# A change to a kernel

A Trainium2 kernel in raw Bass. Each change is traced through the code before it is run; then its result is given, and at the end why.

## The inputs

From the reference program:

~~~python
D_MODEL = 1024
BATCH = 1
SEQ = 256
DEPTH = 2
GRID_W = 64
CTX_LEN = 256
HEAD_DIM = 64
N_Q_HEADS = 12
N_KV_HEADS = 4
Q_PER_KV = N_Q_HEADS // N_KV_HEADS
ATTN_WIDTH = N_Q_HEADS * HEAD_DIM
KV_WIDTH = N_KV_HEADS * HEAD_DIM
N_FOURIER_GROUPS = 4
FOURIER_GROUP_DIM = 64
FOURIER_WIDTH = N_FOURIER_GROUPS * FOURIER_GROUP_DIM
MIX_WIDTH = ATTN_WIDTH + FOURIER_WIDTH
EVEN_IN_WIDTH = ATTN_WIDTH + 2 * KV_WIDTH + FOURIER_WIDTH
EVEN_SPLITS = (ATTN_WIDTH, ATTN_WIDTH + KV_WIDTH, ATTN_WIDTH + 2 * KV_WIDTH)
CONV_WIDTH = D_MODEL
CONV_K = 3
D_FF = 2816
N_EXPERTS = 8
TOP_K = 2
D_EXPERT = 3584
Q_BLOCK = 128
ROPE_THETA = 10000.0
ROPE_AXIS_DIM = HEAD_DIM // 2
NORM_EPS = 1e-6
N_EVEN = (DEPTH + 1) // 2
N_ODD = DEPTH // 2
kernel_name = 'hybrid_fourier_gqa_shortconv_moe_dit'
_drawn_inputs = setup_inputs
def setup_inputs(seed: int = 0) -> dict:
    key = jax.random.key(seed)
    ks = jax.random.split(key, 21)
    D = D_MODEL
    f32 = jnp.float32
    return {
        'x': jax.random.normal(ks[0], (BATCH, SEQ, D), f32),
        'c': jax.random.normal(ks[1], (BATCH, D), f32),
        'ctx': jax.random.normal(ks[2], (BATCH, CTX_LEN, D), f32),
        'c_ctx': jax.random.normal(ks[3], (D,), f32),
        'ada_w': _normal(ks[4], (DEPTH, D, 6 * D), D),
        'ada_b': 0.02 * jax.random.normal(ks[5], (DEPTH, 6 * D), f32),
        'norm_w': 1.0 + 0.05 * jax.random.normal(ks[6], (DEPTH, 4, D), f32),
        'e_w_in': _normal(ks[7], (N_EVEN, D, EVEN_IN_WIDTH), D),
        'e_q_gain': 1.0 + 0.05 * jax.random.normal(ks[8], (N_EVEN, HEAD_DIM), f32),
        'e_k_gain': 1.0 + 0.05 * jax.random.normal(ks[9], (N_EVEN, HEAD_DIM), f32),
        'e_w_out': _normal(ks[10], (N_EVEN, MIX_WIDTH, D), MIX_WIDTH),
        'e_ffn_gate': _normal(ks[11], (N_EVEN, D, D_FF), D),
        'e_ffn_up': _normal(ks[12], (N_EVEN, D, D_FF), D),
        'e_ffn_down': _normal(ks[13], (N_EVEN, D_FF, D), D_FF),
        'o_w_in': _normal(ks[14], (N_ODD, D, 3 * CONV_WIDTH), D),
        'o_conv_w': _normal(ks[15], (N_ODD, CONV_K, CONV_WIDTH), CONV_K),
        'o_w_out': _normal(ks[16], (N_ODD, CONV_WIDTH, D), CONV_WIDTH),
        'o_router': _normal(ks[17], (N_ODD, D, N_EXPERTS), D),
        'o_exp_gate': _normal(ks[18], (N_ODD, N_EXPERTS, D, D_EXPERT), D),
        'o_exp_up': _normal(ks[19], (N_ODD, N_EXPERTS, D, D_EXPERT), D),
        'o_exp_down': _normal(ks[20], (N_ODD, N_EXPERTS, D_EXPERT, D), D_EXPERT),
    }
def setup_inputs(seed=0):
    import zlib
    import numpy as np
    out = dict(_drawn_inputs(seed))
    spreads = {}
    factors = {'e_q_gain': 3.7, 'e_k_gain': 2.891}
    for name, (base, spread) in spreads.items():
        noise = np.random.default_rng([zlib.crc32(name.encode()), seed]).standard_normal(out[name].shape)
        drawn = base * np.exp(spread * noise) if base else spread * noise
        out[name] = jnp.asarray(drawn.astype(out[name].dtype))
    for name, factor in factors.items():
        out[name] = (out[name] * factor).astype(out[name].dtype)
    return out
~~~

## The kernel

This version passes the check below. Parts that the changes do not touch are left out, as marked.

~~~python
from contextlib import ExitStack
import numpy as np
import concourse.bass as bass
from concourse import mybir
P = 128
D = 1024
KD = D // P
SEQ = 256
TB = SEQ // P
CTX = 256
NKB = (SEQ + CTX) // P
HD = 64
NQ, NKV = 12, 4
PAIRS = NQ // 2
AW, KW, FW = NQ * HD, NKV * HD, 256
FG = 64
GRID_W = 64
D_FF = 2816
NF = D_FF // P
E = 8
DE = 3584
NFE = DE // P
EPS = 1e-6
SCALE = HD ** -0.5
RING = 7
# ... lines 26 to 40 stand in the diff
ALU = mybir.AluOpType
ACT = mybir.ActivationFunctionType
AX = mybir.AxisListType.X
ADA1_FROM = 3
def stream_order():
    order = [("mod", 0), ("mod", 2), ("win", 0), ("mod", 1), ("mod", 3), ("win", 1), ("win", 2)]
    ada0 = [("ada0", s, h) for s in range(4) for h in range(2)]
    ada1 = [("ada1", s, h) for s in range(6) for h in range(2)]
    order += ada0[:6] + [("wout", j) for j in range(2)] + ada0[6:]
    for u in range(NF // 2):
        order.append(("gu", u))
        if u >= ADA1_FROM:
            order += ada1[u - ADA1_FROM:u - ADA1_FROM + 1] if u < ADA1_FROM + 6 else []
    order += [("down", j) for j in range(-(-NF // 4))]
    for j in range(6):
        order += [("owin", j), ada1[6 + j]]
    order += [("owout", j) for j in range(2)]
    return order
ORDER = stream_order()
AT = {what: n for n, what in enumerate(ORDER)}
BASE = len(ORDER)
GU_UNITS = NFE // 2
PER_EXPERT = GU_UNITS + NFE // 4
UNITS = BASE + E * PER_EXPERT
assert len(WIDTHS) <= 8
HALF = UNIT // 2
HALVES = 2 * PER_EXPERT
HOME = [0, 1, 2, 3, 4, 5, 6, 7, 8, 9, 10, 11, 12, 13, 14, 15,
        0, 1, 2, 3, 6, 7, 8, 9, 10, 11, 12, 13, 14, 15, 4, 5,
        6, 7, 8, 9, 10, 11, 12, 13, 14, 15]
HOMES = max(HOME) + 1
STAYS = [HOME.count(h) for h in range(HOMES)]
STAY = [HOME[:p].count(HOME[p]) for p in range(HALVES)]
LAST_HOME = HOME[HALVES - 1]
BY_HALVES = [u for u in range(PER_EXPERT) if HOME[2 * u] >= 2 * RING or u in (2 * RING // 2 + 1, PER_EXPERT - 2)]
def signals(p):
    return p % 2 == 0 or p // 2 in BY_HALVES
LANDS = [sum(HOME[p] == h and signals(p) for p in range(HALVES)) for h in range(HOMES)]
LAND = [sum(HOME[q] == HOME[p] and signals(q) for q in range(p)) for p in range(HALVES)]
RETURNED = 96
assert len(HOME) == HALVES and HOME[:2 * RING] == list(range(2 * RING))
def ring_slot(home):
    return (BASE + home // 2) % RING
def base_units(s):
    return (BASE - s + RING - 1) // RING
# ... lines 86 to 92 stand in the diff
        def sb(name, shape, dt=F32):
            return ctx.enter_context(nc.sbuf_tensor(name, shape, dt))
        def sem(name):
            return ctx.enter_context(nc.semaphore(name))
        ring = sb("ring", [P, RING, UNIT])
        x = sb("x", [P, TB, D])
        hT = sb("hT", [P, KD, SEQ])
        xn = sb("xn", [P, TB, D])
        aT = sb("aT", [P, NFE * SEQ])
        hTe = sb("hTe", [P, KD, SEQ])
        wide_acc = sb("acc", [P, 8 * D])
        acc = wide_acc[:, 0:6 * D]
        gg = wide_acc[:, 6 * D:8 * D].rearrange("p (i d) -> p i d", i=2)
        vec = sb("vec", [P, V_END])
        cst = sb("cst", [P, C_END])
        silu_c = sb("silu_c", [P, KD, 2])
        ab = sb("ab", [P, 5, 2, KD])
        mods0 = sb("mods0", [P, 2, KD, 2])
        stat = sb("stat", [P, 128])
        eps = sb("eps", [P, 1])
        widths_at = sb("widths_at", [1, 1], I32)
        row_of = sb("row_of", [P, TB * 2])
        row_at = sb("row_at", [P, TB * 2], I32)
        token_at = sb("token_at", [P, 2, E], I32)
        rows_store = nc.dram_tensor("rows_store", (SEQ, D), F32).ap()
        y_store = nc.dram_tensor("y_store", (SEQ * E, D), F32).ap()
        slot_table = nc.dram_tensor("slot_table", (SEQ * E, 2), F32).ap()
        ps = ctx.enter_context(nc.psum_tensor("ps", [P, 8, BANK], F32))
# ... lines 121 to 159 left out
        before, beats = acc[:, 5632:5760], acc[:, 5760:5888]
# ... lines 161 to 195 left out
        sel_ok, gather_ps, hTe_act, hTe_dve = (
            sem(n) for n in ("sel_ok", "gather_ps", "hTe_act", "hTe_dve"))
        e_ps, e_silu, e_a, eT_ps, eT_ok, selT_ok, ye_ps, ye_act, ye_dve = (
            sem(n) for n in ("e_ps", "e_silu", "e_a", "eT_ps", "eT_ok", "selT_ok", "ye_ps", "ye_act", "ye_dve"))
# ... lines 200 to 224 left out
        def result(width, b):
            if WIDTHS.index(width) < WIDE:
# ... lines 227 to 249 left out
        def _(sp):
# ... lines 251 to 276 left out
            for p in range(HALVES):
# ... lines 278 to 280 left out
                elif home < 2 * RING:
                    sp.wait_ge(used[ring_slot(home)], base_units(ring_slot(home)))
                elif home == 2 * RING:
# ... lines 284 to 306 left out
        def _(pool):
# ... lines 308 to 328 left out
            pool.wait_ge(table_empty, 16)
            pool.memset(zeros, 0.0).then_inc(pchain, 1)
            pool.wait_ge(pchain, 4)
            pool.wait_ge(gu_ps, NF)
            pool.dma_start(y_store.rearrange("(p r) d -> p r d", p=P),
                           zeros.unsqueeze(1).to_broadcast([P, SEQ * E // P, D])).then_inc(y_zero, 16)
            pool.wait_ge(x_ok, 4 * TB)
            for i in range(2):
                pool.dma_start(gg[:, i, :], norm_w[4 + 2 * i + 1:4 + 2 * i + 2, :].to_broadcast([P, D])).then_inc(rows_in, 16)
            pool.wait_ge(red_ps, 13)
            pool.dma_start(ramp, late[:, 0:257]).then_inc(late_in, 16)
            pool.dma_start(acc[:, 5632:5888], late[:, 257:513]).then_inc(late_in, 16)
            pool.wait_ge(xn_ok, 5 * TB)
            pool.dma_start(rows_store.rearrange("(b p) d -> p b d", p=P), xn[:, :, :]).then_inc(rows_out_s, 16)
            pool.wait_ge(table_empty, 16)
            pool.wait_ge(entries_ok, 1)
            for b in range(TB):
                for j in range(2):
                    pool.indirect_dma_start(
                        out=slot_table, in_=entry[:, b, j, :], in_offset=None,
                        out_offset=bass.IndirectOffsetOnAxis(ap=row_at[:, 2 * b + j:2 * b + j + 1], axis=0),
                    ).then_inc(table_s, 16)
            pool.wait_ge(table_s, 16 * 2 * TB)
            by_slot = slot_table.rearrange("(s e) w -> s (e w)", e=E)
            def load_list(o):
                s0, n = LAYOUTS[o]
# ... lines 355 to 364 stand in the diff
            pool.wait_ge(rows_out_s, 16)
            def fetch_rows(e):
                if e == 1:
                    pool.wait_ge(rows_free, 1)
                pool.wait_ge(gather_ps, 4 * e)
                for b in range(TB):
                    pool.indirect_dma_start(
                        out=xn[:, b, :], out_offset=None, in_=rows_store,
# ... lines 373 to 379 stand in the diff
            def fetch_results(dst, j, back):
                for b in range(TB):
                    pool.indirect_dma_start(
                        out=dst[:, b, :], out_offset=None, in_=y_store,
                        in_offset=bass.IndirectOffsetOnAxis(ap=row_at[:, 2 * b + j:2 * b + j + 1], axis=0),
                    ).then_inc(back, 16)
            pool.wait_ge(gather_ps, 4 * E)
            pool.wait_ge(returned, RETURNED * E)
            fetch_results(y_sum, 0, y_back)
            pool.wait_ge(e_ps, E * GU_UNITS)
            fetch_results(y_more, 1, y_more_back)
        @block.scalar
        def _(act):
            links = [0]
            def link(ins):
                links[0] += 1
                ins.then_inc(achain, 1)
                act.wait_ge(achain, links[0])
            def rms(src, junk, st, n):
                link(act.activation(junk, src, ACT.Square, accum_out=st[0]))
                act.activation(st[1], st[0], ACT.Sqrt, bias=eps[:, 0:1], scale=1.0 / n).then_inc(root, 1)
            act.wait_ge(small_in, 32)
            act.activation(silu_c[:, :, :], vec[:, V_C:V_C + 2 * KD].rearrange("p (k v) -> p k v", v=2),
                           ACT.Silu).then_inc(silu_ok, 1)
            act.wait_ge(eps_ok, 1)
            act.wait_ge(x_in_s, 16)
# ... lines 406 to 432 left out
            for blk in range(8):
# ... lines 434 to 442 left out
                elif blk >= 6:
# ... lines 444 to 542 left out
            which = act.alloc_register("act_which")
# ... lines 544 to 548 left out
            with act.Fori(0, E) as e:
                act.reg_alu(which, widths, 7, ALU.bitwise_and)
                act.reg_alu(widths, widths, 3, ALU.logical_shift_right)
                def take_turned(u):
                    act.wait_ge(eT_ps, e * GU_UNITS + u + 1)
                    act.activation(aT_e[:, u, :, :].rearrange("p b n -> p (b n)"), ps[:, 6 + u % 2, :],
                                   ACT.Copy).then_inc(eT_ok, 1)
                def silu_units(wide):
                    for u in range(GU_UNITS):
                        act.wait_ge(e_ps, e * GU_UNITS + u + 1)
                        q = 2 * (u % 2)
                        act.activation(gated_e[:, u % 2, :, :], ps[:, q:q + 2, 0:SEQ], ACT.Silu).then_inc(e_silu, 1)
                        if u and not wide:
                            take_turned(u - 1)
                    if wide:
                        act.sem_inc(eT_ok, GU_UNITS)
                    else:
                        take_turned(GU_UNITS - 1)
                with act.If_lt(which, WIDE):
# ... lines 568 to 583 left out
                def store_blocks(width):
# ... lines 585 to 587 left out
                    for b, (s0, n) in enumerate(BLOCKS[width]):
# ... lines 589 to 595 left out
                def store_from(i):
                    blocks = BLOCKS[WIDTHS[i]]
                    later = [n for n in range(i + 1, len(WIDTHS)) if BLOCKS[WIDTHS[n]] != blocks]
                    if not later:
                        store_blocks(WIDTHS[i])
                        return
                    with act.If_lt(which, later[0]):
                        store_blocks(WIDTHS[i])
# ... lines 604 to 611 left out
        def _(dve):
# ... lines 613 to 620 left out
            def norm_rows(src, dst, st):
# ... lines 622 to 624 left out
                dve.tensor_scalar(dst, src, st[2], None, ALU.mult).then_inc(xn_ok, 1)
# ... lines 626 to 629 left out
            def shift_scale(h):
# ... lines 631 to 633 left out
                link(dve.tensor_tensor(mods0[:, :, ks, :], ps[:, 6, 0:32].rearrange("p (s k v) -> p s k v", s=2, v=2)[:, :, ks, :],
                                       b0.unsqueeze(3).to_broadcast([P, 2, KD // 2, 2]), ALU.add))
                for v in range(2):
                    dve.tensor_copy(ab[:, v, 1, ks], mods0[:, 0, ks, v])
                    last = dve.scalar_tensor_tensor(out=ab[:, v, 0, ks], in0=mods0[:, 1, ks, v], scalar=1.0,
                                                    in1=vec[:, V_G + ks.start:V_G + ks.stop], op0=ALU.add, op1=ALU.mult)
                    if v == 0:
                        link(last)
                        dve.wait_ge(raw_act, 4)
                        for k in range(ks.start, ks.stop):
                            dve.tensor_scalar(hT[:, k, :], hT[:, k, :], ab[:, 0, 0, k:k + 1], ab[:, 0, 1, k:k + 1],
                                              ALU.mult, ALU.add).then_inc(hT_dve, 1)
# ... lines 646 to 655 left out
            def ada_unit(layer, s, h, parts=range(4), cols=slice(0, D)):
# ... lines 657 to 662 left out
                for k in parts:
                    last = dve.scalar_tensor_tensor(out=dst, in0=slot(what)[:, k * D:(k + 1) * D][:, cols],
                                                    scalar=silu_c[:, 4 * h + k, 0:1], in1=dst,
                                                    op0=ALU.mult, op1=ALU.add)
# ... lines 667 to 674 left out
            def head_block(blk):
# ... lines 676 to 683 left out
                dve.tensor_reduce(hcols(0, blk), heads, AX, ALU.add).then_inc(ssum, 1)
                dve.wait_ge(qk_root, blk + 1)
                link(dve.reciprocal(hcols(2, blk), hcols(1, blk)))
                link(dve.tensor_tensor(heads, ps[:, blk, 0:nh * HD].rearrange("p (h d) -> p h d", d=HD),
                                       hcols(2, blk).unsqueeze(2).to_broadcast([P, nh, HD]), ALU.mult))
                if 2 <= blk < NKB:
                    dve.tensor_tensor(heads, heads, gain_t[:, 1, 0:1, :].to_broadcast([P, nh, HD]),
                                      ALU.mult).then_inc(head_ok, 1)
                    return
                b = blk % 2
                dve.tensor_tensor(roped[:, 0:nh * HD].rearrange("p (h d) -> p h d", d=HD), heads,
                                  rope_t[:, w, 0, b:b + 1, :].to_broadcast([P, nh, HD]), ALU.mult)
                for a in range(2):
# ... lines 697 to 699 left out
                    last = dve.tensor_tensor(to, part, tab.unsqueeze(1).to_broadcast([P, nh, 2, 16]), ALU.mult)
                link(last)
                dve.tensor_tensor(dst, roped[:, 0:nh * HD], rotated[:, 0:nh * HD], ALU.add).then_inc(head_ok, 1)
                dve.wait_ge(head_ok, blk + 1)
            dve.wait_ge(tables_in, 64)
            for w in range(2):
                for c in range(2):
                    last = dve.tensor_tensor(rope_t[:, w, c, :, :], rope_t[:, w, c, :, :],
                                             gain_t[:, w, c:c + 1, :].to_broadcast([P, TB, HD]), ALU.mult)
            link(last)
            head_block(0)
            for n, blks in enumerate([(1, 2, 3), (4, 5), (6,)]):
# ... lines 712 to 714 left out
            for n in range(TB * NQ + 6):
# ... lines 716 to 725 left out
                if 0 <= m < TB * NQ:
                    dve.wait_ge(prob, m + 1)
                    link(dve.reciprocal(att[:, 2, m:m + 1], att[:, 1, m:m + 1]))
                    dve.tensor_scalar(probs[:, m % 4, :], probs[:, m % 4, :], att[:, 2, m:m + 1], None,
                                      ALU.mult).then_inc(norm_p, 1)
# ... lines 731 to 735 left out
            def gate_half(i, bank):
                half = gg[:, i // 2, (i % 2) * BANK:(i % 2 + 1) * BANK]
                dve.tensor_tensor(half, half, ps[:, bank, :], ALU.mult).then_inc(red_ok, 1)
            def rows_out(bank):
                dve.tensor_copy(red_rows, ps[:, bank, :]).then_inc(rows_ok, 1)
            def factors(pre, bank, g):
# ... lines 742 to 745 left out
                dve.scalar_tensor_tensor(out=blocks(ab[:, pre, 0, :]), in0=src[:, 2:4, :], scalar=1.0,
                                         in1=blocks(vec[:, V_G + KD * g:V_G + KD * (g + 1)]), op0=ALU.add,
                                         op1=ALU.mult).then_inc(red_ok, 1)
# ... lines 749 to 760 left out
            def add_y(post, b):
                st = post_stat(post, b)
                for h in range(2):
                    dve.wait_ge(y_sq, 2 * (TB * post + b) + h + 1)
                    cols = slice(h * BANK, (h + 1) * BANK)
                    dve.tensor_tensor(xn[:, b, cols], y_bank(post, b)[:, h, :], gg[:, post % 2, cols], ALU.mult)
# ... lines 767 to 769 left out
                for h in range(2):
                    cols = slice(h * BANK, (h + 1) * BANK)
                    dve.scalar_tensor_tensor(out=x[:, b, cols], in0=xn[:, b, cols], scalar=st[2], in1=x[:, b, cols],
                                             op0=ALU.mult, op1=ALU.add).then_inc(x_ok, 1)
            def post_pre(post, pre, last_factors=None):
                for b in range(TB):
# ... lines 776 to 780 left out
                    for k in range(KD // 2, KD):
                        dve.tensor_scalar(hT[:, k, b * P:(b + 1) * P], ps[:, 5 + 2 * b, (k % 4) * P:(k % 4 + 1) * P],
                                          ab[:, pre, 0, k:k + 1], ab[:, pre, 1, k:k + 1], ALU.mult,
                                          ALU.add).then_inc(hT_dve, 1)
# ... lines 785 to 788 left out
            for j in range(NF):
                dve.wait_ge(silu_out, j + 1)
                dve.tensor_tensor(aT[:, j * SEQ:(j + 1) * SEQ], gated[:, j % 4, :], ps[:, j % 4, SEQ:2 * SEQ],
                                  ALU.mult).then_inc(a_ok, 1)
# ... lines 793 to 804 left out
            for j in range(KD):
                r = j % 2
                dve.wait_ge(c_out, j + 1)
                link(dve.tensor_tensor(conv_in[:, r, 1:SEQ + 1], conv_c[:, r, :], ps[:, 2 * r + 1, 0:SEQ], ALU.mult))
                link(dve.tensor_scalar(conv_s[:, r, :], conv_in[:, r, 0:SEQ], vec[:, V_CONV + j:V_CONV + j + 1],
                                       None, ALU.mult))
                for t in (1, 2):
                    c = V_CONV + KD * t + j
                    link(dve.scalar_tensor_tensor(out=conv_s[:, r, :], in0=conv_in[:, r, t:t + SEQ],
                                                  scalar=vec[:, c:c + 1], in1=conv_s[:, r, :], op0=ALU.mult,
                                                  op1=ALU.add))
                dve.tensor_tensor(aT[:, j * SEQ:(j + 1) * SEQ], conv_s[:, r, :], ps[:, 2 * r, 0:SEQ],
                                  ALU.mult).then_inc(z_ok, 1)
# ... lines 818 to 829 left out
            dve.tensor_tensor(router_s, router, ab[:, 4, 0, :].unsqueeze(2).to_broadcast([P, KD, E]), ALU.mult)
            link(dve.tensor_tensor(shift_r, router.rearrange("p k e -> p e k"),
                                   ab[:, 4, 1, :].unsqueeze(1).to_broadcast([P, E, KD]), ALU.mult))
            dve.tensor_reduce(shift_sum, shift_r, AX, ALU.add).then_inc(router_ok, 1)
# ... lines 834 to 842 left out
            for b in range(TB):
                dve.wait_ge(logit_ps, b + 1)
                last = dve.scalar_tensor_tensor(out=logit[:, b, :], in0=ps[:, 3 * b, 0:E],
                                                scalar=pre_stat(4, b)[2], in1=shift_logit, op0=ALU.mult, op1=ALU.add)
# ... lines 847 to 850 left out
            dve.tensor_tensor(duel[:, :, :, 0, :], others, selves, ALU.is_ge)
            link(dve.tensor_tensor(duel[:, :, :, 1, :], others, selves, ALU.is_gt))
            both = duel.rearrange("p b e h f -> p b (e h f)")
            link(dve.tensor_tensor(both, both, beats.unsqueeze(1).to_broadcast([P, TB, 2 * E * E]), ALU.mult))
            link(dve.tensor_reduce(rank, duel.rearrange("p b e h f -> p b e (h f)"), AX, ALU.add))
# ... lines 856 to 858 left out
            link(dve.tensor_tensor(rank, second, logit, ALU.mult))
            dve.tensor_reduce(rt[:, 1, :], rank, AX, ALU.add)
# ... lines 861 to 863 left out
            link(dve.scalar_tensor_tensor(out=slot_of, in0=ps[:, 1, 0:TB * E].rearrange("p (b e) -> p b e", b=TB),
                                          scalar=1.0, in1=chosen, op0=ALU.add, op1=ALU.mult))
# ... lines 866 to 873 left out
            link(dve.tensor_scalar(wsum, count, float(WIDTHS[0]), None, ALU.is_gt))
            for w in WIDTHS[1:-1]:
                link(dve.scalar_tensor_tensor(out=wsum, in0=count, scalar=float(w), in1=wsum, op0=ALU.is_gt, op1=ALU.add))
            link(dve.tensor_tensor(wsum, wsum, pow8, ALU.mult))
            link(dve.tensor_reduce(hstat[0:1, 1, 0:1], wsum, AX, ALU.add))
            dve.tensor_copy(widths_at[:, :], hstat[0:1, 1, 0:1]).then_inc(width_ok, 1)
            def take_gather(count):
                for k in range(KD // 2, KD):
                    if k % 2 == 0:
                        dve.wait_ge(gather_ps, count + k // 2 + 1)
                    dve.tensor_scalar(hTe[:, k, :], ps[:, k // 2, (k % 2) * SEQ:(k % 2 + 1) * SEQ],
                                      ab[:, 4, 0, k:k + 1], ab[:, 4, 1, k:k + 1], ALU.mult,
                                      ALU.add).then_inc(hTe_dve, 1)
            for k in range(KD // 2, KD):
                if k % 2 == 0:
                    dve.wait_ge(gather_ps, k // 2 + 1)
                dve.tensor_scalar(hTe[:, k, 0:P], ps[:, k // 2, (k % 2) * SEQ:(k % 2) * SEQ + P],
                                  ab[:, 4, 0, k:k + 1], ab[:, 4, 1, k:k + 1], ALU.mult, ALU.add).then_inc(hTe_dve, 1)
            dve.wait_ge(exp_out, 1)
            link(dve.tensor_scalar(rt[:, 5, :], rt[:, 4, :], 1.0, None, ALU.add))
            link(dve.reciprocal(rt[:, 6, :], rt[:, 5, :]))
            link(dve.tensor_tensor(rt[:, 7, :], rt[:, 4, :], rt[:, 6, :], ALU.mult))
            for j in range(2):
                dve.tensor_copy(entry[:, :, j, 0], token_ids)
                dve.tensor_copy(entry[:, :, j, 1], rt[:, 6 + j, :])
            link(dve.scalar_tensor_tensor(out=logit, in0=slot_of, scalar=float(E),
                                          in1=expert_ids.unsqueeze(1).to_broadcast([P, TB, E]),
                                          op0=ALU.mult, op1=ALU.add))
            link(dve.tensor_tensor(first, first, logit, ALU.mult))
            link(dve.tensor_tensor(second, second, logit, ALU.mult))
            at = row_of.rearrange("p (b j) -> p b j", j=2)
            link(dve.tensor_reduce(at[:, :, 0], first, AX, ALU.add))
            link(dve.tensor_reduce(at[:, :, 1], second, AX, ALU.add))
            dve.tensor_copy(row_at[:, :], row_of[:, :]).then_inc(entries_ok, 1)
            dve.sem_inc(ye_dve, 2)
            dve.wait_ge(y_zero, 16)
            widths, which, wide, list0, list1 = (
                dve.alloc_register(f"dve_{n}") for n in ("widths", "which", "wide", "list0", "list1"))
            dve.wait_ge(width_ok, 1)
            dve.reg_load(widths, widths_at[0:1, 0:1])
            def next_width():
# ... lines 915 to 922 stand in the diff
                dve.reg_alu(list1, list1, wide, ALU.add)
                dve.reg_alu(list1, list1, E, ALU.mult)
                dve.reg_alu(list0, list0, E - 1, ALU.add)
                dve.reg_alu(list1, list1, E - 1, ALU.add)
                dve.wait_ge(lists_in, 16 * sum(P // n for _, n in LAYOUTS))
                for b, r in enumerate((list0, list1)):
                    at = bass.ds(dve.snap(r, min_val=0, max_val=len(LAYOUTS) * E - 1), 1)
                    last = dve.tensor_scalar(selT[:, b, :], iota, slot_list[:, at, 0], slot_list[:, at, 1],
                                             ALU.is_equal, ALU.mult)
                last.then_inc(selT_ok, 1)
            with dve.Fori(0, E) as e:
                for u in range(GU_UNITS):
                    dve.wait_ge(e_silu, e * GU_UNITS + u + 1)
                    q = 2 * (u % 2)
                    dve.tensor_tensor(aT_e[:, u, :, :], gated_e[:, u % 2, :, :], ps[:, q:q + 2, SEQ:2 * SEQ],
                                      ALU.mult).then_inc(e_a, 1)
                with dve.If(e < E - 1):
                    take_gather(e * 4 + 4)
                    next_width()
                with dve.Else():
                    weigh()
                    dve.wait_ge(y_back, 16 * TB)
                    for b in range(TB):
                        last = dve.tensor_scalar(y_sum[:, b, :], y_sum[:, b, :], rt[:, 6, b:b + 1], None, ALU.mult)
                    link(last)
                    dve.wait_ge(y_more_back, 16 * TB)
                    for b in range(TB):
                        last = dve.scalar_tensor_tensor(out=y_sum[:, b, :], in0=y_more[:, b, :],
                                                        scalar=rt[:, 7, b:b + 1], in1=y_sum[:, b, :],
                                                        op0=ALU.mult, op1=ALU.add)
# ... lines 953 to 960 left out
        def _(pe):
# ... lines 962 to 1132 left out
            def turn(pre, b, before=None):
                if pre < 4:
                    pe.wait_ge(xn_ok, TB * pre + b + 1)
                else:
                    pe.wait_ge(x_ok, 2 * (TB * 2 + b) + 1)
                rows = xn if pre < 4 else x
                for k in range(KD):
                    if pre == 4 and k == KD // 2:
                        pe.wait_ge(x_ok, 2 * (TB * 2 + b) + 2)
                    last = pe.transpose(ps[:, 4 + 2 * b + k // 4, (k % 4) * P:(k % 4 + 1) * P],
                                        rows[:, b, k * P:(k + 1) * P], ident)
                    if k == 0 and before:
                        used_up(last, before)
                last.then_inc(xT_ok, 1)
# ... lines 1147 to 1149 left out
            def project(units, per_unit, nblocks, lhs, pre, inserted, lhs_ok=None):
                for b in range(TB):
# ... lines 1152 to 1167 left out
                    for k in range(nblocks - 4, nblocks):
                        unit = units[k // per_unit]
                        w = slot(unit).rearrange("p (k n) -> p k n", k=per_unit)
                        if b == 1 and k == nblocks - 2:
                            turn(pre, 0)
# ... lines 1173 to 1199 left out
            for j in range(4):
                if j == 2:
                    wait_landed(pe, ("gu", 1))
                if j == 3:
                    turn(2, 1, ("wout", 1))
# ... lines 1205 to 1242 left out
            for i in range(6):
                if i == 3:
                    turn(3, 1, ("down", -(-NF // 4) - 1))
# ... lines 1246 to 1250 left out
            for i in range(3 * KD):
# ... lines 1252 to 1259 left out
                elif i == 3:
# ... lines 1261 to 1281 left out
            for b in range(TB):
                if b == 1:
                    pe.addr_align(256, offset=0, max_nops=0)
                    stay_warm(6)
                    turn(4, 1)
# ... lines 1287 to 1312 left out
            def turn_expert(e):
                pe.wait_ge(rows_back, e * 32 + 32)
                pe.wait_ge(e_a, e * GU_UNITS + GU_UNITS)
# ... lines 1316 to 1321 left out
            def landed_of(e, i, h=0):
                p = 2 * i + h
                home = HOME[p]
                if signals(p):
                    pe.wait_ge(home_landed(home), e * (16 * LANDS[home]) + landed_earlier(home) + 16 * (LAND[p] + 1))
# ... lines 1327 to 1331 left out
            pe.wait_ge(xn_ok, 5 * TB)
            pe.wait_ge(sel_ok, 1)
            gather(slice(0, P))
            on_pe, program = {pe.engine}, nc.cur_bb.parent
            widths, which, pair, at = (pe.alloc_register(f"pe_{n}") for n in ("widths", "which", "pair", "expert"))
            def next_width():
                pe.reg_alu(which, widths, 7, ALU.bitwise_and)
                pe.reg_alu(pair, widths, 63, ALU.bitwise_and)
                pe.reg_alu(widths, widths, 3, ALU.logical_shift_right)
            def enter_arm(name, follows, last_name, last_work):
                tests = [(which, WIDTHS.index(follows[1]), follows)] if follows else []
                tests += [(pair, WIDTHS.index(w) + 8 * WIDTHS.index(then), ("b", w)) for w, then in COPY_FOR.items()]
                tests += [(which, i, ("a", w)) for i, w in enumerate(WIDTHS[:-1])]
                for n, (reg, value, (copy, width)) in enumerate(tests):
                    pe.br_eq(reg, value, on_true=f"arm{width}{copy}", on_false=f"{name}_not{n}")
                    nc.switch_bb(f"{name}_not{n}")
                pe.br(f"{name}_widest")
                with nc.body(last_name, parent=program, valid_engines=on_pe):
                    last_work()
                    if last_name.startswith("last64"):
                        pe.br("experts_done")
                nc.switch_bb(f"{name}_widest")
                pe.addr_align(256, offset=255, max_nops=0)
                pe.br(f"arm{WIDTHS[-1]}a")
            def is_wide(width):
                return WIDTHS.index(width) >= WIDE
# ... lines 1358 to 1363 stand in the diff
            def turn(e, width, u, tile):
                pe.wait_ge(e_a, e * GU_UNITS + u + 1)
                if u >= 2:
                    pe.wait_ge(eT_ok, e * GU_UNITS + u - 1)
                for b, (s0, n) in enumerate(BLOCKS[width]):
                    if n == 32 and u % 2 == 0:
                        continue
# ... lines 1371 to 1380 stand in the diff
                    for b, g, k in wide_steps(width):
                        if (b, g, k) == (0, 0, KD // 2):
                            landed_of(e, u, 1)
                        if u == 0 and (b, g) == (0, 0) and k >= KD // 2:
                            pe.wait_ge(hTe_dve, e * 4 + k - KD // 2 + 1)
                        c = k % 4 * 512 + g * 256 + b * P
                        w = half_at(u, k // 4)[:, c:c + P]
                        last = pe.matmul(ps[:, 2 * (u % 2) + b, g * SEQ:g * SEQ + width], w, hTe[:, k, 0:width],
                                         start=(k == 0), stop=(k == KD - 1))
                        if count < len(done):
                            half_done(last, done[count], 1)
                        elif (b, g, k) == (1, 1, KD // 2):
                            half_done(last, u, 0)
                        count += 1
                    for b, (s0, n) in enumerate([] if is_wide(width) else BLOCKS[width]):
                        tiles = P // n
                        if tiles == 4 and u % 2 == 0:
                            continue
                        bank = 2 * (u % 2) + b
                        finished = ([] if b < len(BLOCKS[width]) - 1 else [u - 1, u] if tiles == 4 else [u])
# ... lines 1401 to 1407 stand in the diff
                                w = half_at(v, k // 4)[:, k % 4 * 512:(k % 4 + 1) * 512]
                                to = ps[n * r:n * (r + 1), bank, :]
                                if tiles > 1:
                                    w = w.rearrange("p (g c n) -> p g c n", g=2, c=2)[:, :, r % 2, :]
                                    to = to.rearrange("p (g c n) -> p g c n", g=2, c=2)[:, :, 0, :]
                                last = pe.matmul(to, hTe[:, k, s0:s0 + n], w, start=(k == 0), stop=(k == KD - 1))
                                if count < len(done):
                                    half_done(last, done[count], 1)
# ... lines 1416 to 1426 stand in the diff
                blocks = list(enumerate(BLOCKS[width]))
                final = NFE // 4 - 1
                for d in range(NFE // 4):
                    landed_of(e, GU_UNITS + d)
                    pe.wait_ge(e_a if is_wide(width) else eT_ok, e * GU_UNITS + 2 * d + 2)
                    if d == final and len(blocks) * 2 - (blocks[-1][1][1] < P) < 4:
                        pe.sem_inc(ye_ps, 4 - len(blocks) * 2 + (blocks[-1][1][1] < P))
                    passes = [(b, h) for b, (s0, n) in (blocks[::-1] if d == final else blocks)
                              for h in (((1, 0) if d == final else (0, 1)) if n == P else (0,))]
                    for b, h in passes:
                        s0, n = BLOCKS[width][b]
                        tiles = P // n
                        parts = [h] if tiles == 1 else range(tiles)
                        cols = D // max(tiles, 2)
                        bank = 4 + 2 * b + h if is_wide(width) else 4 + b
                        for f in range(4):
                            if f == 2 and (b, h) == passes[0]:
                                landed_of(e, GU_UNITS + d, 1)
                            j = 4 * d + f
                            w = half_at(GU_UNITS + d, f // 2)[:, f % 2 * D:(f % 2 + 1) * D]
                            u = j // 2 if tiles < 4 else 2 * d + 1
                            c = n * (f % 2 if tiles < 4 else f)
                            a_T = aT_e[:, u, b, c:c + n]
                            if is_wide(width):
                                a_T = aT_e[:, j // 2, j % 2, s0:s0 + n]
                            for part in parts:
# ... lines 1453 to 1457 left out
                                elif f == 2 and (b, h) == passes[-1] and part == parts[0]:
                                    half_done(last, GU_UNITS + d, 0)
# ... lines 1460 to 1462 left out
                        elif (b, h) == passes[-1]:
                            half_done(last, GU_UNITS + d, 1)
                        if d == 0 and b == 0 and not is_wide(width):
                            turn(e, width, GU_UNITS - 1, n)
# ... lines 1467 to 1474 left out
                if is_wide(width):
                    pe.sem_inc(eT_ps, GU_UNITS)
            def combine(width):
# ... lines 1478 to 1480 left out
                blocks = BLOCKS[width]
                for b, (s0, n) in enumerate(blocks):
                    cols = min(D // (P // n), BANK)
                    for part in range(BANK // cols):
# ... lines 1485 to 1487 left out
                        for i in range(4):
# ... lines 1489 to 1493 left out
                            last = pe.matmul(ps[:, i, part * cols:(part + 1) * cols], selT[rows, b, t * P:(t + 1) * P],
                                             ys, start=False, stop=final)
                            if final:
                                last.then_inc(y_ps, 1)
                            elif cols < BANK:
                                last.then_inc(comb_part, 1)
            pe.wait_ge(width_ok, 1)
            pe.reg_load(widths, widths_at[0:1, 0:1])
            pe.reg_mov(at, 0)
            next_width()
            for i, width in enumerate(WIDTHS[:-1]):
                pe.br_eq(which, i, on_true=f"first{width}", on_false=f"first_not{width}")
                nc.switch_bb(f"first_not{width}")
            pe.br(f"first{WIDTHS[-1]}")
            def enter_first(width):
                with nc.body(f"first{width}", parent=program, valid_engines=on_pe):
                    if is_wide(width):
                        pe.wait_ge(sel_ok, 2)
                        pe.wait_ge(hTe_act, 4)
                        pe.wait_ge(hTe_dve, 4)
                        gather(slice(P, SEQ)).then_inc(rows_free, 1)
                        pe.wait_ge(hTe_wide, KD)
                    else:
                        pe.sem_inc(rows_free, 1)
                    if width in COPY_FOR:
                        code = WIDTHS.index(width) + 8 * WIDTHS.index(COPY_FOR[width])
# ... lines 1520 to 1526 stand in the diff
                pe.br(f"arm{WIDTHS[0]}a")
            for copy, width in ARMS:
                if (copy, width) == ("b", 96):
                    with nc.body("copies_pad", parent=program, valid_engines=on_pe):
                        pe.addr_align(256, offset=32, max_nops=0)
                        pe.br("arm96b")
                with nc.body(f"arm{width}{copy}", parent=program, valid_engines=on_pe):
                    e = pe.snap(at, min_val=0, max_val=E - 1)
                    pe.wait_ge(hTe_act, e * 4 + 4)
                    gate_up(e, width)
                    next_width()
                    down(e, width)
                    pe.reg_alu(at, at, 1, ALU.add)
                    pe.br_lt(at, E, on_true=f"after{width}{copy}", on_false=f"last{width}{copy}")
# ... lines 1541 to 1551 stand in the diff
    import concourse.bacc as bacc
    from concourse.bass_utils import run_bass_kernel_spmd
    a = {k: np.ascontiguousarray(v) for k, v in inputs.items()}
    f32 = np.float32
    stream = np.empty((UNITS, P, UNIT), f32)
    ada_w = a["ada_w"].reshape(2, KD, P, 6, D)
    cols = [h * HD + i for h in HEAD_ORDER for i in range(HD)]
    w_in = a["e_w_in"][0]
    w_in = np.concatenate([w_in[:, AW:AW + 2 * KW], w_in[:, cols], w_in[:, AW + 2 * KW:]], axis=1)
    w_out = np.concatenate([a["e_w_out"][0][cols], a["e_w_out"][0][AW:]], axis=0)
    def rows(w, j):
        return w[4 * j * P:4 * (j + 1) * P].reshape(-1, P, D).transpose(1, 0, 2).reshape(P, -1)
    def gate_up(g, u, j):
        gu = np.stack([g[:, 2 * j * P:2 * (j + 1) * P], u[:, 2 * j * P:2 * (j + 1) * P]])
        return gu.reshape(2, KD, P, 2, P)
    o_in = a["o_w_in"][0].reshape(KD, P, 3, KD, P).transpose(1, 3, 2, 0, 4).reshape(P, 6, UNIT)
    for n, (kind, *j) in enumerate(ORDER):
        if kind == "mod":
            half = ada_w[0, :, :, j[0] // 2, (j[0] % 2) * BANK:(j[0] % 2 + 1) * BANK]
            stream[n] = half.transpose(1, 0, 2).reshape(P, UNIT)
        elif kind == "win":
            stream[n] = w_in[:, BANK * j[0]:BANK * (j[0] + 1)].reshape(KD, P, BANK).transpose(1, 0, 2).reshape(P, UNIT)
        elif kind in ("ada0", "ada1"):
            layer = int(kind[3])
            s = j[0] + 2 * (layer == 0)
            stream[n] = ada_w[layer, 4 * j[1]:4 * j[1] + 4, :, s, :].transpose(1, 0, 2).reshape(P, UNIT)
        elif kind == "wout":
            stream[n] = rows(w_out, j[0])
        elif kind == "gu":
            stream[n] = gate_up(a["e_ffn_gate"][0], a["e_ffn_up"][0], j[0]).transpose(2, 3, 0, 1, 4).reshape(P, UNIT)
        elif kind == "down":
# ... lines 1583 to 1585 left out
        elif kind == "owin":
# ... lines 1587 to 1589 left out
    for e in range(E):
        for j in range(GU_UNITS):
            gu = gate_up(a["o_exp_gate"][0, e], a["o_exp_up"][0, e], j)
            stream[BASE + e * PER_EXPERT + j] = gu.transpose(2, 1, 0, 3, 4).reshape(P, UNIT)
        for j in range(NFE // 4):
            stream[BASE + e * PER_EXPERT + GU_UNITS + j] = rows(a["o_exp_down"][0, e], j)
# ... lines 1596 to 1638 left out
~~~

## The check

Each version is built for the chip and then run in the instruction-level simulator with its race detector on. The run must end, and the outputs must be finite and agree with the reference within bounds. A version can fail by a data race, a semaphore race, a deadlock, NaN or inf, wrong values, a read of memory that it has not written, or a refusal by the build. The simulator fills memory that was never written with NaN and refuses most reads of bytes that still belong to an earlier tile.

## Change 1, to the kernel above

~~~diff
--- before.py
+++ after.py
@@ -26,15 +26,15 @@
 UNIT = 4096
 BANK = 512
 PART = 256
-WIDTHS = (64, 96, 128, 144, 160, 192, 256)
-WIDE = 2
-ARMS = [("a", 64), ("a", 96), ("a", 144), ("b", 96), ("b", 64), ("a", 128), ("a", 160), ("a", 192), ("a", 256)]
+WIDTHS = (32, 64, 96, 128, 144, 160, 256)
+WIDE = 3
+ARMS = [("a", 32), ("a", 64), ("a", 96), ("a", 144), ("b", 96), ("b", 64), ("a", 128), ("a", 160), ("a", 256)]
 FOLLOWS = {ARMS[i][::-1]: ARMS[i + 1] for i in range(len(ARMS) - 1) if ARMS[i][1] in (64, 96)}
 COPY_FOR = {64: 128, 96: 64}
 TURN_AFTER = 4
-BLOCKS = {64: [(0, 64)], 96: [(0, 64), (64, 32)], 128: [(0, 128)], 144: [(0, 128), (128, 32)],
+BLOCKS = {32: [(0, 32)], 64: [(0, 64)], 96: [(0, 64), (64, 32)], 128: [(0, 128)], 144: [(0, 128), (128, 32)],
           160: [(0, 128), (128, 32)],
-          192: [(0, 128), (128, 64)], 256: [(0, 128), (128, 128)]}
+          256: [(0, 128), (128, 128)]}
 HEAD_ORDER = [h for g in range(2) for i in range(3) for h in (6 * g + i, 6 * g + 3 + i)]
 F32 = mybir.dt.float32
 I32 = mybir.dt.int32
@@ -86,7 +86,7 @@
 V_C, V_B0, V_G, V_CONV, V_ROUTER, V_END = 0, 16, 32, 64, 88, 152
 C_ID, C_ONE, C_REV, C_PICK, C_ROWS, C_POW, C_EXP, C_TOK, C_END = 0, 128, 256, 264, 266, 270, 278, 286, 288
 EMPTY = 65536.0
-LAYOUTS = [(0, 64), (0, 128), (64, 32), (128, 32), (128, 64), (128, 128)]
+LAYOUTS = [(0, 32), (0, 64), (0, 128), (64, 32), (128, 32), (128, 128)]
 def build(nc, stream, x_in, ctx_in, vecs, consts, rope, dft, gains, ada_b, norm_w, late, out):
     ctx = ExitStack()
     with ctx:
@@ -355,10 +355,10 @@
                 for r in range(P // n):
                     pool.dma_start(slot_list[n * r:n * (r + 1), o * E:(o + 1) * E, :].rearrange("p e w -> p (e w)"),
                                    by_slot[s0:s0 + n, :]).then_inc(lists_in, 16)
-            load_list(1)
+            load_list(2)
             load_list(5)
             pool.wait_ge(lists_in, 32)
-            for b, o in enumerate((1, 5)):
+            for b, o in enumerate((2, 5)):
                 last = pool.tensor_copy(token_at[:, b, :], slot_list[:, o * E:(o + 1) * E, 0])
             last.then_inc(token_at_ok, 1)
             pool.wait_ge(token_at_ok, 1)
@@ -373,7 +373,7 @@
                         in_offset=bass.IndirectOffsetOnAxis(ap=token_at[:, b, e:e + 1], axis=0),
                         bounds_check=SEQ - 1, oob_is_err=False).then_inc(rows_back, 16)
             fetch_rows(1)
-            for o in (0, 2, 3, 4):
+            for o in (0, 1, 3, 4):
                 load_list(o)
             for e in range(2, E):
                 fetch_rows(e)
@@ -915,8 +915,10 @@
                 dve.reg_alu(widths, widths, 3, ALU.logical_shift_right)
             def weigh():
                 dve.reg_alu(which, widths, 7, ALU.bitwise_and)
+                dve.reg_alu(list0, which, WIDTHS.index(64), ALU.is_ge)
                 dve.reg_alu(wide, which, WIDE, ALU.is_ge)
-                dve.reg_alu(list0, wide, E, ALU.mult)
+                dve.reg_alu(list0, list0, wide, ALU.add)
+                dve.reg_alu(list0, list0, E, ALU.mult)
                 dve.reg_alu(wide, which, WIDTHS.index(160), ALU.is_ge)
                 dve.reg_alu(list1, which, wide, ALU.subtract)
                 dve.reg_alu(wide, which, WIDE, ALU.is_lt)
@@ -1358,6 +1360,8 @@
             def wide_steps(width):
                 return [(b, g, k) for b in range(2) for g in range(2) for k in range(KD)] if is_wide(width) else []
             def done_before(width, u):
+                if width == 32 and u < GU_UNITS:
+                    return [u - 3, u - 2] if u % 2 and u >= 3 else []
                 if not is_wide(width) and any(n == 32 for _, n in BLOCKS[width]):
                     return [] if u % 2 else [u - 2, u - 1] if u else []
                 return [u - 1] if u else []
@@ -1371,10 +1375,13 @@
                     for c in range(0, P, tile):
                         last = pe.matmul(ps[c:c + tile, 6 + u % 2, b * 256:b * 256 + P],
                                          aT_e[:, u, b, c:c + tile], ident, start=True, stop=True)
-                last.then_inc(eT_ps, 1)
+                last.then_inc(eT_ps, 2 if width == 32 else 1)
             def gate_up(e, width):
                 for u in range(GU_UNITS):
                     landed_of(e, u)
+                    if width == 32 and u % 2 == 0:
+                        landed_of(e, u, 1)
+                        continue
                     if u >= 2:
                         pe.wait_ge(e_a, e * GU_UNITS + u - 1)
                     done, count = done_before(width, u), 0
@@ -1401,7 +1408,7 @@
                         for k in range(KD):
                             if b == 0 and k == KD // 2:
                                 landed_of(e, u, 1)
-                            if u == 0 and k >= KD // 2:
+                            if u == (1 if width == 32 else 0) and k >= KD // 2:
                                 pe.wait_ge(hTe_dve, e * 4 + k - KD // 2 + 1)
                             for r in range(tiles):
                                 v = u if tiles < 4 else u - 1 + r // 2
@@ -1416,11 +1423,14 @@
                                 elif k == KD // 2 and r < len(finished):
                                     half_done(last, finished[r], 0)
                                 count += 1
-                    last.then_inc(e_ps, 1)
+                    last.then_inc(e_ps, 2 if width == 32 else 1)
                     if u == 1:
                         pe.wait_ge(ye_act, e * 2 + 2)
                         pe.wait_ge(ye_dve, e * 2 + 2)
-                    if u and not is_wide(width):
+                    if width == 32:
+                        if u >= 3:
+                            turn(e, width, u - 2, 32)
+                    elif u and not is_wide(width):
                         turn(e, width, u - 1, BLOCKS[width][-1 if u % 2 else 0][1])
             def down(e, width):
                 done, count = done_before(width, GU_UNITS), 0
@@ -1520,7 +1530,7 @@
                         pe.br_eq(pair, code, on_true=f"arm{width}b", on_false=f"first{width}_copy_a")
                         nc.switch_bb(f"first{width}_copy_a")
                     pe.br(f"arm{width}a")
-            for width in (96, 64):
+            for width in (96, 64, 32):
                 enter_first(width)
             with nc.body("first_pad", parent=program, valid_engines=on_pe):
                 pe.addr_align(256, offset=0, max_nops=0)
@@ -1541,11 +1551,11 @@
                     nc.switch_bb(f"after{width}{copy}")
                     enter_arm(f"after{width}{copy}", FOLLOWS.get((width, copy)), f"last{width}{copy}",
                               (lambda: combine(width)) if width == 64 else (lambda: pe.br(f"last{width}")))
-            for width in WIDTHS[1:]:
+            for width in [w for w in WIDTHS if w != 64]:
                 with nc.body(f"last{width}", parent=program, valid_engines=on_pe):
                     combine(width)
                     pe.br("experts_done")
-            for width in WIDTHS[2:]:
+            for width in WIDTHS[WIDE:]:
                 enter_first(width)
             nc.switch_bb("experts_done", parent=program)
 def kernel(**inputs):
~~~

### Trace

1. The hunks in order.
 - Constants: `WIDTHS` gains 32 and loses 192, `WIDE` becomes 3, and `ARMS` and `BLOCKS` follow.
 - `LAYOUTS` gains (0, 32) and loses (128, 64).
 - Pool: list numbers 1 and (0, 2, 3, 4) become 2 and (0, 1, 3, 4). Touches `slot_list`, `lists_in`, `token_at`.
 - DVE `weigh`: `list0` arithmetic.
 - PE `done_before`: a case for 32, which decides ring releases.
 - PE `turn`: `eT_ps` rises by 2 for 32.
 - PE `gate_up`: even units are skipped for 32, the `hTe_dve` wait moves to u=1, `e_ps` rises by 2, and `turn(u - 2)` runs from u=3.
 - PE control flow: first, arm and last bodies for 32.

2. Do the list numbers still name the right layouts? `which` is 0 to 6 for 32, 64, 96, 128, 144, 160, 256. `list0` is (which>=1)+(which>=3), so 0 for 32, 1 for 64 and 96, and 2 for the wide ones: (0,32), (0,64), (0,128). For `list1`, 96 gives 2-0+1=3, which is (64,32); 144 gives 4; 160 gives 5-1=4, which is (128,32); 256 gives 6-1=5, which is (128,128). Widths without a second block point at some loaded list whose result `combine` does not take. These agree with `BLOCKS`.

3. Pool loads lists 2 and 5 first, with P//128=1 DMA each, so `lists_in` reaches 32 as waited. The remaining numbers 0, 1, 3, 4 complete the six. DVE waits for `16 * sum(P // n for _, n in LAYOUTS)`, that is 16*(4+2+1+4+4+1)=256, and the loads make 16 DMAs. There are still six layouts, so an index of at most 6*E-1 stays in the same range.

4. Ring releases for 32, with GU_UNITS=14. u=1: `done` is empty, and at k=4 `finished` is [0, 1], so half 0 of both is released. u=3: `done` is [0, 1], so half 1 of both is released on the first two matmuls, after the u=1 matmuls. u=13: `done` is [10, 11]. `down` calls `done_before(32, 14)`, which falls to the n==32 branch and returns [12, 13]. Every half is released once. The skipped even unit calls `landed_of` for both halves before the odd unit uses them. No half is missed.

5. Can the counters deadlock? `e_ps` takes 7 steps of 2, making 14. ACT runs silu 0, silu 1, then `take_turned(0)`, which needs `eT_ps` 1. PE at u=3 waits for `e_a` 2, which silu 0 and 1 permit, then runs turn(1) and raises `eT_ps` to 2. ACT takes 0, silu 2 (`e_ps` is 4), takes 1, silu 3, and then needs `eT_ps` 3. PE at u=5 needs `e_a` 4, which is available, and turn(3) needs `eT_ok` >= 2, also available. At the end, u=13 runs turn(11) and `eT_ps` is 12. ACT takes 10 and 11 around silu 12 and 13. `down` at d=0 waits for `eT_ok` 2 and then runs turn(13), bringing 14. The chain moves on every trip.

6. What do ACT and DVE read on the skipped even units? `ps[:, q:q + 2, ...]` with q=0 is banks 0 and 1, holding gathered data, and aT_e[:, 0] receives finite junk. `down` uses `u = ... 2 * d + 1` for four tiles, and `turn` reads odd u only. Junk in even slots is not consumed.

7. Bank reuse inside the expert: odd u writes bank 2*(1)+0=2 each time. u=3 waits for `e_a` e*14+2, so DVE has consumed units 0 and 1. u=13 waits for 12. Those rewrites are ordered.

8. Who used bank 2 before u=1? The gather. DVE's `take_gather` reads `ps[:, k // 2, (k % 2) * SEQ:...]` for k from 4 to 7, which is banks 2 and 3, and the opening copy for expert 0 reads the same banks. ACT's share is released by `hTe_act`. Which wait covers DVE's share?

9. An arm starts with `pe.wait_ge(hTe_act, e * 4 + 4)`. In other widths u=0 writes banks 0 and 1, and on its k>=4 steps waits for `hTe_dve` e*4+1 up to e*4+4. Bank 2 is touched only at u=1, after DVE's four reads. That wait guarded hTe and, through its place, banks 2 and 3.

10. For 32, u=0 ends at `continue` with only `landed_of` waits. u=1 runs k=0 at once: `if u >= 2` skips `e_a`, and the moved wait holds only for `k >= KD // 2`. So k=0..3, four tiles each, are 16 matmuls with `to = ps[n * r:n * (r + 1), bank, :]`, bank 2, columns 0:128 and 256:384, on all four quadrants. The k=0 ones have start=True. DVE may still be reading k=4 (columns 0:256) and k=5 (columns 256:512) of that bank.

11. Does an earlier wait order this? For expert 0, `first32` adds only `pe.sem_inc(rows_free, 1)`. PE has waited for `width_ok`, but DVE raises that just before its `hTe` copies. For later experts, `turn_expert` waits for `e_a`, which precedes `take_gather`; the later `down` waits name `eT_ok`, raised by ACT, or `e_a` again for wide widths. `ye_dve` is waited for at u==1, after the matmuls. The `landed_of` waits depend on DMA completions released by PE, or for expert 0 in part by DVE's earlier `ada_unit` work. No printed wait covers DVE's reads; lines 1316-1321 and 1467-1474 are left out.

12. The consequence: the Trainium skill's PSUM page states that TensorE and VectorE on one bank and quadrant at the same time collide with no arbitration, and tells authors to guard by bank. Here the columns overlap too, so gathered values can be overwritten before DVE takes them.

13. Control flow: `first32`, `arm32a` and `last32` all exist, since the last loop covers every width but 64. `FOLLOWS` keeps its four keys. `combine` for 32 uses cols 256 and two parts. In `down`, one 32-row block adds 3 to `ye_ps`, as 64 does. No break is visible there.

14. Weighing: list numbers, releases and counters close. The unordered PE write of bank 2 against DVE's gather reads stays open and is met whenever an expert takes width 32. That depends on the routing, which is data; an expert with at most 32 tokens is plausible at a mean of 64 among widths up to 256. A data race on PSUM is forecast, with wrong values as the lesser alternative.

Verdict before the run: it fails with a data race (chance of passing: 14 in 100).

### Result

The version failed with a data race.

~~~text
PsumBankConflict: PSUM bank conflict (core 0): PE WRITE(ps) and the earlier DVE READ(ps) both use PSUM bank 2, partitions 0-31, and nothing orders them: the earlier instruction is DVE instruction #425 and engine PE is only synchronized with DVE instructions through #423.
Prior Instruction I-2245 : DVE TensorScalarPtr out=[dt.float32@hTe_set+1280:[[2048, 128], [1, 128]]] in=[dt.float32@ps_set+1280:[[4096, 128], [1, 128]], dt.float32@ab_set+69:[[80, 128], [1, 1]], dt.float32@ab_set+77:[[80, 128], [1, 1]]] op0=AluOpType.mult reverse0=False op1=AluOpType.add reverse1=False apply_transpose=False is_tensor_scalar_addr=False is_scalar_tensor_tensor=False is_tensor_tensor_scan=False negate_second_output=False  update:S[hTe_dve]++1
Current Instruction I-4179 :  PE Matmult wait:S[landed6]>=R[PE_tmp_4175] out=[dt.float32@ps_set+1024:[[4096, 32], [256, 2], [1, 128]]] in=[dt.float32@ring_set+20480:[[28672, 128], [256, 2], [1, 128]], dt.float32@hTe_set:[[2048, 128], [1, 32]]] start_tensor_calc=True stop_tensor_calc=False tile_size=(128, 32) tile_position=(0, 0) 
~~~

## Trying a fix

Steps 8 to 11 found this. DVE #425 reads `ps_set+1280`, bank 2, as k=5 of expert 0's opening copy; PE, ordered through #423, writes `ps_set+1024` at u=1, k=0. PE needs the second `hTe_dve` increment of each expert before that write.

~~~diff
--- before.py
+++ after.py
@@ -1385,4 +1385,6 @@
                     if u >= 2:
                         pe.wait_ge(e_a, e * GU_UNITS + u - 1)
+                    if width == 32 and u == 1:
+                        pe.wait_ge(hTe_dve, e * 4 + 2)
                     done, count = done_before(width, u), 0
                     for b, g, k in wide_steps(width):
~~~

Count e*4+2 covers DVE's k=4 and k=5, its only gather reads of bank 2. Bank 3 is not written by width 32, and the k=7 wait still precedes `e_ps`. DVE's copies need nothing from these matmuls, so no cycle appears; later increments follow the counted ones. The remaining risk is a fault in left-out store or combine lines for one 32-row block, which this early failure may have hidden. Chance of passing: 80 in 100.

The patched version passed the check.

The run confirms that the second `hTe_dve` count, taken before u=1's first matmul, orders the bank 2 accesses; the patched version was not run on a chip. It cures the fault and keeps the change whole. It gives up the overlap of the k=0..3 matmuls with DVE's k=4 and k=5 copies, and makes the moved waits at those two k redundant. No other printed place needs the same mend.

## Why change 1 failed

The deciding rule is the bank rule of the PSUM page of the Trainium skill: no two engines on one bank and quadrant at once. Before the change, u=0 wrote no bank but 0 and 1 (for widths 64 and 96 only bank 0, where step 9 names both), and its k>=4 waits ran before u=1 touched bank 2. A chip can be harmed: that page reports collision errors and wrong reads, and the write can also destroy values not yet copied.

The trace in hindsight. Steps 9 and 10 decided it and hold: the old wait also guarded banks 2 and 3 by its place, and 16 matmuls (4 k by 4 tiles) precede the moved wait.

The result settles step 11 for expert 0: no unseen line orders the pair. It also shows that width 32 is reached there, which step 14 left to the routing. For later experts step 11 rests on left-out lines, and the message does not settle them; the patched version waits at every expert of width 32. Its pass showed no second fault behind the first, so the counters, releases and list numbers that the trace closed raised nothing in this check.

To carry over. When a change skips a loop's first trip and moves a semaphore wait to a later one, check every buffer that the old position guarded: here the wait protected the PSUM bank being evacuated as well as the operand it fills.
